# Differential attention and pooling block followed by routed and shared expert MLPs

A Trainium2 kernel in raw Bass, and a series of changes to it. Each change is traced through the code, then its result is given.

The kernel runs attention and pooling over 512 tokens, routes each token to 8 of 64 experts, and then adds a shared expert and a final normalisation. The routed part is a loop over `nb` blocks of 128 slots: Pool gathers rows of `hbuf` into `xg` and scatters `ysb` to `ybuf`, the PE does the transposes and matmuls, ACT applies `Silu` and copies half of `pp[0]`, and DVE builds indices, forms `hmid` and copies `hTs` and the other half of `pp[0]`. SP streams expert weights through four slots of `ring`. Each engine runs its own instruction stream, so every hand-over of a buffer between engines is ordered by a counting semaphore, with compute steps adding 1 and DMAs adding 16. `s_hm`, `s_hte`, `s_yeA` and `s_yeD` each get one increment before the block loop, so block b's own increment brings them to b + 2.

## The inputs

The reference program's inputs, by name, type and shape:

~~~text
x: float32 [1, 512, 1024]
c: float32 [1, 1024]
ctx: float32 [1, 256, 1024]
c_ctx: float32 [1024]
w_ada: float32 [1, 1024, 6144]
b_ada: float32 [1, 6144]
g_pre_mix: float32 [1, 1024]
g_post_mix: float32 [1, 1024]
g_pre_ffn: float32 [1, 1024]
g_post_ffn: float32 [1, 1024]
w_in: float32 [1, 1024, 2048]
lambda_q1: float32 [1, 64]
lambda_k1: float32 [1, 64]
lambda_q2: float32 [1, 64]
lambda_k2: float32 [1, 64]
g_subln: float32 [1, 128]
w_pool: float32 [1, 4, 128, 128]
b_pool: float32 [1, 512]
pool_scale: float32 [1, 512]
w_out: float32 [1, 1024, 1024]
w_router: float32 [1, 1024, 64]
router_bias: float32 [1, 64]
w_e_gate: float32 [1, 64, 1024, 256]
w_e_up: float32 [1, 64, 1024, 256]
w_e_down: float32 [1, 64, 256, 1024]
w_sh_gate: float32 [1, 1024, 256]
w_sh_up: float32 [1, 1024, 256]
w_sh_down: float32 [1, 256, 1024]
~~~

## The kernel

This version passes the check below. Parts that the changes do not touch are left out, as marked.

~~~python
from contextlib import ExitStack
import concourse.bass as bass
import numpy as np
from concourse import mybir
F32 = mybir.dt.float32
I32 = mybir.dt.int32
U32 = mybir.dt.uint32
ALU = mybir.AluOpType
ACT = mybir.ActivationFunctionType
AX = mybir.AxisListType.X
P = 128
D = 1024
KD = D // P
T = 512
NT = T // P
CTX = 256
NC_ = CTX // P
KEYS = CTX + T
NKEY = KEYS // P
HEADS = 4
E = 64
TOPK = 8
F = 256
FJ = F // P
GRID_W = 64
EPS = 1e-6
LAM_INIT = 0.2
SCALE = 64 ** -0.5
ROUTED_SCALE = 2.5
WINDOWS = (2, 4, 8, 16)
FAR = 8192.0
MAXB = E + T * TOPK // P
EW = 3 * KD * F
IOTA = 640
PAD = 8
TP = T + 2 * PAD
C_ID = 0
C_ROPE = C_ID + P
C_TRI = C_ROPE + 2 * T
C_ONE = C_TRI + P
C_IOTA = C_ONE + P
C_JLT = C_IOTA + IOTA
C_TOK = C_JLT + 64
C_TOK8 = C_TOK + NT
C_PART = C_TOK8 + NT
C_FAC = C_PART + 1
C_EPS = C_FAC + 64
NCONST = C_EPS + 1
def constants():
    c = np.zeros((P, NCONST), np.float32)
    p = np.arange(P)
# ... lines 52 to 54 left out
    t = np.arange(T)
    pos = np.where((f // 32 == 0)[:, None], (t // GRID_W)[None], (t % GRID_W)[None]).astype(np.float32)
    angle = (pos * freqs[f % 16][:, None]).astype(np.float32)
    c[:, C_ROPE:C_ROPE + T] = np.cos(angle)
    c[:, C_ROPE + T:C_ROPE + 2 * T] = np.sin(angle) * np.where(f % 32 < 16, -1.0, 1.0)[:, None]
    c[:, C_TRI:C_TRI + P] = p[:, None] < p[None]
    c[:, C_ONE:C_ONE + P] = 1.0
    c[:, C_IOTA:C_IOTA + IOTA] = np.arange(IOTA)
    c[:, C_JLT:C_JLT + 64] = (np.arange(8)[None] < np.arange(8)[:, None]).reshape(1, 64)
    for a in range(NT):
        c[:, C_TOK + a] = a * P + p - FAR
# ... lines 66 to 68 left out
    for g, w in enumerate(WINDOWS):
        for side, ts in enumerate((range(8), range(T - 8, T))):
            for i, tt in enumerate(ts):
                fac[g, side, i] = w / (min(tt + w - w // 2, T) - max(tt - w // 2, 0))
    c[:, C_FAC:C_FAC + 64] = fac.reshape(1, 64)
    c[:, C_EPS] = EPS
    return c
def build(nc, a, hbuf, ybuf, out):
    with ExitStack() as ctx:
        def sb(name, shape, dt=F32):
            return ctx.enter_context(nc.sbuf_tensor(name, shape, dt))
        def sem(name):
            return ctx.enter_context(nc.semaphore(name))
        ring = sb("ring", [P, 4 * EW])
        actT = sb("actT", [P, 6144])
        xres = sb("xres", [P, NT, D])
        cst = sb("cst", [P, NCONST])
        heads = sb("heads", [P, 10240])
        rows = sb("rows", [P, 4096])
        vec = sb("vec", [P, 256])
        lamv = sb("lamv", [P, 4, 64])
        tab = sb("tab", [1, 448], I32)
        ntab = sb("ntab", [1, 1], I32)
        slotf = sb("slotf", [P, 4])
        gidx = sb("gidx", [P, 1], U32)
        sidx = sb("sidx", [P, 1], U32)
        pp = [ctx.enter_context(nc.psum_tensor(f"pp{i}", [P, 1024], F32)) for i in range(4)]
        ident = cst[:, C_ID:C_ID + P]
        ones = cst[:, C_ONE:C_ONE + P]
        w_in = ring[:, 0:16384].rearrange("p (k n) -> p k n", k=KD)
        wa0 = ring[:, 16384:24576].rearrange("p (k n) -> p k n", k=KD)
# ... lines 100 to 222 left out
        s_yrs = sem("y_rms")
        s_x1 = sem("x1_ready")
        s_hrs = sem("h_rms")
        s_h = sem("h_ready")
        s_htp = sem("h_transposed")
        s_hte0 = sem("hT_evacuated")
        s_lg = sem("router_logits")
# ... lines 230 to 237 left out
        s_sf = sem("slot_values_kept")
        s_gi = sem("gather_indices")
        s_gt = sem("gathered")
        s_xt = sem("block_transposed")
        s_xte = sem("block_evacuated")
        s_gu = sem("gate_up")
        s_sil = sem("block_silu")
        s_hm = sem("hidden")
        s_ht = sem("hidden_transposed")
        s_hte = sem("hidden_evacuated")
        s_si = sem("scatter_indices")
        s_dn = sem("down")
        s_yeA = sem("down_evacuated_act")
        s_yeD = sem("down_evacuated_dve")
        s_scat = sem("scattered")
        s_routed = sem("all_scattered")
        s_pinit = sem("buffers_cleared")
        s_yin = [sem(f"contributions_loaded{i}") for i in range(2)]
        s_comb = sem("contributions_summed")
        s_shp = sem("shared_gate_up")
        s_shs = sem("shared_silu")
        s_shm = sem("shared_hidden")
        s_shd = sem("shared_down")
        s_she = sem("shared_added")
        s_frs = sem("final_rms")
        s_fin = sem("final_ready")
        s_yfree = sem("y_buffer_free")
        s_pgo = sem("pool_passed")
        s_ca = sem("act_order")
        s_cd = sem("dve_order")
        block = ctx.enter_context(nc.Block())
        NSMALL = 12
        def kp(w, n):
            return w.rearrange("(p k) n -> p k n", k=n)
        @block.sync
        def _(sp):
# ... lines 274 to 281 left out
            for cc in range(8):
# ... lines 283 to 295 left out
                sp.dma_start(wac[cc % 2], wada[:, :, c0:c0 + 512]).then_inc(s_wac[cc % 2], 16)
            def load_expert(e, j):
                w = ring[:, j * EW:(j + 1) * EW]
                for s, name in enumerate(("w_e_gate", "w_e_up")):
                    sp.dma_start(w[:, s * KD * F:(s + 1) * KD * F],
                                 a[name][0, e].rearrange("(p k) f -> p (k f)", k=KD)).then_inc(s_we[j], 16)
                sp.dma_start(w[:, 2 * KD * F:], a["w_e_down"][0, e].rearrange("(p j) n -> p (j n)", j=FJ))\
                  .then_inc(s_we[j], 16)
            sp.wait_ge(s_adr, 8)
            load_expert(2, 2)
            load_expert(3, 3)
            sp.wait_ge(s_gac, 1)
            sp.dma_start(grow[:, 0, :], a["g_post_ffn"].to_broadcast([P, D])).then_inc(s_gpf, 16)
            sp.wait_ge(s_oT, HEADS)
            sp.dma_start(w_r, kp(a["w_router"][0], KD)).then_inc(s_wr, 16)
            sp.wait_ge(s_gac, 2)
            sp.dma_start(wsg, kp(a["w_sh_gate"][0], KD)).then_inc(s_wsh, 16)
            sp.dma_start(wsu, kp(a["w_sh_up"][0], KD)).then_inc(s_wsh, 16)
            sp.dma_start(wsd, a["w_sh_down"][0].rearrange("(j p) n -> p j n", p=P)).then_inc(s_wsh, 16)
            sp.wait_ge(s_y, NT)
            load_expert(0, 0)
            sp.wait_ge(s_fin, 1)
            load_expert(1, 1)
            sp.wait_ge(s_h, NT)
            sp.dma_start(brow, a["router_bias"].to_broadcast([P, E])).then_inc(s_rb, 16)
            sp.wait_ge(s_tab, 1)
            with sp.Fori(1, E // 4) as g:
                for j in range(4):
                    e = sp.snap(g * 4 + j)
                    done = sp.value_load(tab[0:1, bass.ds(e + (256 - 4), 1)], min_val=1, max_val=MAXB)
                    w = ring[:, j * EW:(j + 1) * EW]
                    srcs = [a["w_e_gate"][0, bass.ds(e, 1)].rearrange("a (p k) f -> p (a k f)", k=KD),
                            a["w_e_up"][0, bass.ds(e, 1)].rearrange("a (p k) f -> p (a k f)", k=KD),
                            a["w_e_down"][0, bass.ds(e, 1)].rearrange("a (p j) n -> p (a j n)", j=FJ)]
                    sp.wait_ge(s_dn, done)
                    for s in range(3):
                        sp.dma_start(w[:, s * KD * F:(s + 1) * KD * F], srcs[s]).then_inc(s_we[j], 16)
            sp.wait_ge(s_routed, 1)
            for t in range(NT):
                if t >= 2:
                    sp.wait_ge(s_comb, t - 1)
                sp.dma_start(yin[t % 2], ybuf[t * P * TOPK:(t + 1) * P * TOPK, :]
                             .rearrange("(p k) n -> p (k n)", k=TOPK)).then_inc(s_yin[t % 2], 16)
            for t in range(NT):
                sp.wait_ge(s_fin, t + 2)
                sp.dma_start(out[0, t * P:(t + 1) * P, :], acc[:, t, :]).then_inc(s_out, 16)
            sp.wait_ge(s_out, 16 * NT)
        @block.gpsimd
        def _(pool):
            pool.wait_ge(s_htp, NT)
            pool.wait_ge(s_hst, 16 * NT)
            pool.memset(xg, 0.0).then_inc(s_pinit, 1)
            pool.wait_ge(s_pinit, 1)
            nb = None
            def gather():
                pool.indirect_dma_start(xg, None, hbuf[:, :], bass.IndirectOffsetOnAxis(gidx[:, 0:1], 0),
                                        bounds_check=T - 1, oob_is_err=False).then_inc(s_gt, 16)
            pool.wait_ge(s_gi, 1)
            gather()
            pool.sem_inc(s_yfree, 1)
            nb = pool.value_load(ntab[0:1, 0:1], min_val=E, max_val=MAXB - 1)
            with pool.Fori(0, nb) as b:
                n1 = pool.snap(b + 1)
                n2 = pool.snap(b + 2)
                n16 = pool.snap(b * 16 + 16)
                pool.wait_ge(s_xt, n1)
                pool.wait_ge(s_gi, n2)
                pool.sem_inc(s_pgo, 1)
                gather()
                pool.wait_ge(s_yeA, n2)
                pool.wait_ge(s_yeD, n2)
                pool.wait_ge(s_si, n1)
                pool.sem_inc(s_pgo, 1)
                pool.indirect_dma_start(ybuf[:, :], bass.IndirectOffsetOnAxis(sidx[:, 0:1], 0), ysb, None,
                                        bounds_check=T * TOPK - 1, oob_is_err=False).then_inc(s_scat, 16)
                pool.wait_ge(s_scat, n16)
                pool.sem_inc(s_yfree, 1)
            n_gt = pool.snap(nb * 16 + 16)
            pool.wait_ge(s_gt, n_gt)
            pool.sem_inc(s_routed, 1)
        @block.scalar
        def _(act):
            order = [0]
            def then(ins):
                order[0] += 1
                ins.then_inc(s_ca, 1)
                act.wait_ge(s_ca, order[0])
            act.dma_start(cst[:], a["consts"]).then_inc(s_small, 16)
            act.dma_start(c2[:, 0, :], a["c"][0].rearrange("(p k) -> p k", k=KD)).then_inc(s_small, 16)
# ... lines 385 to 395 left out
            for t in range(NC_ + NT):
                if t == 0:
                    act.wait_ge(s_ctx, 16)
                if t == NC_:
                    act.wait_ge(s_x, 16)
                src = ctx_in[:, t, :] if t < NC_ else xres[:, t - NC_, :]
                then(act.activation(actT[:, 0:D], src, ACT.Square, accum_out=ssq[:, t:t + 1]))
            act.activation(rstd, ssq, ACT.Sqrt, scale=1.0 / D, bias=cst[:, C_EPS:C_EPS + 1]).then_inc(s_sq, 1)
            for t in range(NC_ + NT):
                act.wait_ge(s_tp, t + 1)
                dst = hcT[:, :, t * P:(t + 1) * P] if t < NC_ else hxT[:, :, (t - NC_) * P:(t - NC_ + 1) * P]
                act.copy(dst, pp[t % 2][:, :].rearrange("p (k t) -> p k t", k=KD)).then_inc(s_tev, 1)
            act.wait_ge(s_mod, 1)
            then(act.activation(dots, dots, ACT.Exp))
            act.sem_inc(s_sq, 1)
            for n in range(22):
                bank = pp[(n % 4) // 2][:, 512 * (n % 2):512 * (n % 2) + 512]
                act.wait_ge(s_ip, n + 1)
                if n < 4:
                    act.copy(kT[:, n, 0:CTX], bank[:, 0:CTX]).then_inc(s_ipe, 1)
                elif n < 12:
                    if n >= 6:
                        act.wait_ge(s_rope, n - 5)
                    act.copy(raw[:, n % 2, :], bank).then_inc(s_ipe, 1)
                elif n < 16:
                    act.copy(pT[:, n - 12, :], bank).then_inc(s_ipe, 1)
                else:
                    act.copy(vv[:, n - 16, :], bank).then_inc(s_ipe, 1)
            for u in range(16):
                act.wait_ge(s_nmx, u + 1)
# ... lines 426 to 431 left out
                if u >= 2:
                    act.wait_ge(s_o, u - 1)
                act.copy(aT[:, u % 2], pp[2][:, 0:KEYS].rearrange("p (c q) -> p c q", c=NKEY)).then_inc(s_aTe, 1)
                act.wait_ge(s_o, u + 1)
                then(act.copy(oall[:, u, :], pp[3][:, 0:P]))
                then(act.activation(junk[:, 0:P], oall[:, u, :], ACT.Square, accum_out=ossq[:, u:u + 1]))
                act.sem_inc(s_oe, 1)
            act.activation(orst, ossq, ACT.Sqrt, scale=1.0 / P, bias=cst[:, C_EPS:C_EPS + 1]).then_inc(s_ors, 1)
            for t in range(NT):
                act.wait_ge(s_y, t + 1)
                then(act.copy(y1[:, t, :], pp[t][:, :]))
                then(act.activation(junk, y1[:, t, :], ACT.Square, accum_out=yssq[:, t:t + 1]))
                act.activation(yrst[:, t:t + 1], yssq[:, t:t + 1], ACT.Sqrt, scale=1.0 / D,
                               bias=cst[:, C_EPS:C_EPS + 1]).then_inc(s_yrs, 1)
            for t in range(NT):
                act.wait_ge(s_x1, t + 1)
                then(act.activation(junk, xres[:, t, :], ACT.Square, accum_out=hssq[:, t:t + 1]))
                act.activation(hrst[:, t:t + 1], hssq[:, t:t + 1], ACT.Sqrt, scale=1.0 / D,
                               bias=cst[:, C_EPS:C_EPS + 1]).then_inc(s_hrs, 1)
            act.sem_inc(s_fin, 1)
            for t in range(NT):
                act.wait_ge(s_h, t + 1)
                act.dma_start(hbuf[t * P:(t + 1) * P, :], y1[:, t, :]).then_inc(s_hst, 16)
            for t in range(NT):
                act.wait_ge(s_htp, t + 1)
                act.copy(hT[:, :, t * P:(t + 1) * P], pp[t][:, :].rearrange("p (k t) -> p k t", k=KD))\
                   .then_inc(s_hte0, 1)
            act.wait_ge(s_lg, 1)
            act.activation(rt[:, 0, :], pp[0][:, 0:NT * E], ACT.Exp, scale=-1.0).then_inc(s_lge, 1)
            def evacuate_block(n):
                act.wait_ge(s_xt, n)
                act.copy(xT, pp[1][:, :].rearrange("p (k s) -> p k s", k=KD)).then_inc(s_xte, 1)
            evacuate_block(1)
            act.sem_inc(s_yeA, 1)
            act.wait_ge(s_tab, 1)
            nb = act.value_load(ntab[0:1, 0:1], min_val=E, max_val=MAXB - 1)
            with act.Fori(0, nb) as b:
                act.wait_ge(s_gu, b + 1)
                act.activation(sg, pp[2][:, 0:F], ACT.Silu).then_inc(s_sil, 1)
                evacuate_block(b + 2)
                act.wait_ge(s_dn, b + 1)
                act.wait_ge(s_yfree, b + 1)
                act.copy(ysb[:, 512:], pp[0][:, 512:]).then_inc(s_yeA, 1)
            for j in range(FJ):
                act.wait_ge(s_shp, j + 1)
                act.activation(sgs[:, j, :], pp[0][:, 512 * j:512 * j + 512], ACT.Silu).then_inc(s_shs, 1)
            for t in range(NT):
                act.wait_ge(s_she, t + 1)
                then(act.activation(heads[:, 6144:7168], acc[:, t, :], ACT.Square, accum_out=fssq[:, t:t + 1]))
                act.activation(frst[:, t:t + 1], fssq[:, t:t + 1], ACT.Sqrt, scale=1.0 / D,
                               bias=cst[:, C_EPS:C_EPS + 1]).then_inc(s_frs, 1)
        @block.tensor
        def _(pe):
# ... lines 485 to 504 left out
            for n in range(22):
# ... lines 506 to 508 left out
                for k in range(KD):
                    if n < 4:
                        o, l, r = bank[:, 0:CTX], w_in[:, k, 512 + n * P:512 + (n + 1) * P], hcT[:, k, :]
                    elif n < 16:
                        c0 = (n - 4) * P if n < 12 else 1536 + (n - 12) * P
                        o, l, r = bank, w_in[:, k, c0:c0 + P], hxT[:, k, :]
                    else:
# ... lines 516 to 526 left out
            for cc in range(8):
# ... lines 528 to 536 left out
                last.then_inc(s_adr, 1)
            def scores(u):
                h, qb = divmod(u, NT)
                if u:
                    pe.wait_ge(s_exp, 2 * u)
                for s in range(2):
                    for c0, n in ((0, 512), (512, 256)):
                        last = pe.matmul(pp[s][:, c0:c0 + n], qT[64 * s:64 * s + 64, h, qb * P:(qb + 1) * P],
                                         kT[64 * s:64 * s + 64, h, c0:c0 + n], start=True, stop=True)
                last.then_inc(s_sc, 1)
# ... lines 547 to 582 left out
            for t in range(NT):
                pe.wait_ge(s_h, t + 1)
                for k in range(KD):
                    last = pe.transpose(pp[t][:, k * P:(k + 1) * P], y1[:, t, k * P:(k + 1) * P], ident)
                last.then_inc(s_htp, 1)
            pe.wait_ge(s_wr, 16)
            pe.wait_ge(s_hte0, NT)
# ... lines 590 to 594 left out
            pe.wait_ge(s_sel, 1)
            for t in range(NT):
                for c in range(t + 1):
                    pe.matmul(pp[1][:, t * E:(t + 1) * E], ones if c < t else cst[:, C_TRI:C_TRI + P],
                              selt[:, c, :], start=(c == 0), stop=(c == t))
            for c in range(NT):
                last = pe.matmul(pp[1][:, 512:512 + E], ones, selt[:, c, :], start=(c == 0), stop=(c == NT - 1))
            last.then_inc(s_rk, 1)
            pe.wait_ge(s_bt, 1)
            for i in range(3):
                last = pe.matmul(pp[2][0:1, i * P:(i + 1) * P], btab[:, i:i + 1], ident, start=True, stop=True)
            last.then_inc(s_btr, 1)
            def slots(eb, n):
                pe.wait_ge(s_oh, n)
                for c in range(NT):
                    last = pe.matmul(pp[3][:, 0:4], oneh[:, c, :],
                                     rtab[:, c, :, :].rearrange("p e w -> p (e w)")[:, bass.ds(eb * 4, 4)],
                                     start=(c == 0), stop=(c == NT - 1))
                last.then_inc(s_im, 1)
            def transpose_block(gathered):
                pe.wait_ge(s_gt, gathered)
                for k in range(KD):
                    last = pe.transpose(pp[1][:, k * P:(k + 1) * P], xg[:, k * P:(k + 1) * P], ident)
                last.then_inc(s_xt, 1)
            pe.wait_ge(s_tab, 1)
            slots(pe.value_load(tab[0:1, 0:1], min_val=0, max_val=E - 1), 1)
            transpose_block(16)
            nb = pe.value_load(ntab[0:1, 0:1], min_val=E, max_val=MAXB - 1)
            wflat = ring[:, :]
            with pe.Fori(0, nb) as b:
                eb = pe.value_load(tab[0:1, bass.ds(b, 1)], min_val=0, max_val=E - 1)
                en = pe.value_load(tab[0:1, bass.ds(b + 1, 1)], min_val=0, max_val=E - 1)
                el = pe.value_load(tab[0:1, bass.ds(b + 320, 1)], min_val=3, max_val=E - 1)
                pe.wait_ge(s_sf, b + 1)
                slots(en, b + 2)
                for j in range(4):
                    pe.wait_ge(s_we[j], ((el + (4 - j)) // 4) * 48)
                w0 = pe.snap((eb % 4) * EW)
                pe.wait_ge(s_xte, b + 1)
                pe.wait_ge(s_hm, b + 1)
                gu = wflat[:, bass.ds(w0, 2 * KD * F)].rearrange("p (s k f) -> p s k f", s=2, k=KD)
                for k in range(KD):
                    last = pe.matmul(pp[2][:, 0:2 * F].rearrange("p (s f) -> p s f", s=2), xT[:, k, :], gu[:, :, k, :],
                                     start=(k == 0), stop=(k == KD - 1))
                last.then_inc(s_gu, 1)
                transpose_block(b * 16 + 32)
                pe.wait_ge(s_hm, b + 2)
                pe.wait_ge(s_hte, b + 1)
                for j in range(FJ):
                    last = pe.transpose(pp[2][:, 512 + j * P:512 + (j + 1) * P], hmid[:, j, :], ident)
                last.then_inc(s_ht, 1)
                pe.wait_ge(s_hte, b + 2)
                pe.wait_ge(s_yeA, b + 1)
                pe.wait_ge(s_yeD, b + 1)
                dn = wflat[:, bass.ds(w0 + 2 * KD * F, FJ * D)]
                for n in range(2):
                    for j in range(FJ):
                        last = pe.matmul(pp[0][:, 512 * n:512 * n + 512], hTs[:, j, :],
                                         dn[:, j * D + 512 * n:j * D + 512 * n + 512],
                                         start=(j == 0), stop=(j == FJ - 1))
                last.then_inc(s_dn, 1)
            pe.wait_ge(s_wsh, 48)
            pe.wait_ge(s_yeA, nb + 1)
            pe.wait_ge(s_yeD, nb + 1)
            pe.wait_ge(s_xte, nb + 1)
            for j in range(FJ):
                for s, w in enumerate((wsg, wsu)):
                    for k in range(KD):
                        last = pe.matmul(pp[s][:, 512 * j:512 * j + 512], w[:, k, j * P:(j + 1) * P], hT[:, k, :],
                                         start=(k == 0), stop=(k == KD - 1))
                last.then_inc(s_shp, 1)
            pe.wait_ge(s_shm, FJ)
            for t in range(NT):
# ... lines 668 to 675 left out
        def _(dve):
            order = [0]
            def then(ins):
                order[0] += 1
                ins.then_inc(s_cd, 1)
                dve.wait_ge(s_cd, order[0])
            dve.wait_ge(s_sq, 1)
            then(dve.reciprocal(rstd, rstd))
            for t in range(NC_ + NT):
                src = ctx_in[:, t, :] if t < NC_ else xres[:, t - NC_, :]
                if t >= 4:
                    dve.wait_ge(s_tp, t - 3)
                dve.tensor_scalar(xn[:, t % 4], src.rearrange("p (q k) -> p k q", k=KD), rstd[:, t:t + 1], None,
                                  ALU.mult).then_inc(s_xn, 1)
            for i in range(2):
# ... lines 691 to 751 left out
            dve.scalar_tensor_tensor(arow[:, 2], arow[:, 2], 1.0, grow[:, 1], ALU.add, ALU.mult).then_inc(s_gac, 1)
            dve.wait_ge(s_sq, 2)
            then(dve.tensor_tensor(lam, dots[:, 1:2], dots[:, 0:1], ALU.subtract))
            then(dve.tensor_scalar(lam, lam, LAM_INIT, None, ALU.subtract))
            for u in range(16):
# ... lines 757 to 759 left out
                then(last)
                dve.tensor_scalar(nmx, mx, -SCALE, None, ALU.mult).then_inc(s_nmx, 1)
                dve.wait_ge(s_exp, 2 * u + 2)
                then(dve.reciprocal(rl, lsum))
# ... lines 764 to 779 left out
            for t in range(NT):
                dve.wait_ge(s_yrs, t + 1)
                then(dve.reciprocal(yrst[:, t:t + 1], yrst[:, t:t + 1]))
                then(dve.scalar_tensor_tensor(y1[:, t, :], y1[:, t, :], yrst[:, t:t + 1], arow[:, 0],
                                              ALU.mult, ALU.mult))
                dve.tensor_tensor(xres[:, t, :], xres[:, t, :], y1[:, t, :], ALU.add).then_inc(s_x1, 1)
            for t in range(NT):
                dve.wait_ge(s_hrs, t + 1)
# ... lines 788 to 794 left out
            ex, bi, msk, tmp, inc = (rt[:, i, :].rearrange("p (c e) -> p c e", c=NT) for i in range(5))
            dve.wait_ge(s_hst, 16 * NT)
            dve.wait_ge(s_lge, 1)
            dve.wait_ge(s_rb, 16)
# ... lines 799 to 822 left out
            for t in range(NT):
                def spread(c0):
                    return tnb[:, c0 + t * 8:c0 + t * 8 + 8].rearrange("p (g a) -> p g a", a=1).to_broadcast([P, 8, 8])
                b3 = bi[:, t, :].rearrange("p (g j) -> p g j", g=8)
                then(dve.tensor_tensor(b3, b3, spread(64), ALU.mult))
                then(dve.tensor_tensor(b3, b3, spread(96), ALU.add))
                then(dve.max(m8[:, 0:8], bi[:, t, :]))
                then(dve.match_replace(out=msk[:, t, :], in_to_replace=m8[:, 0:8], in_values=bi[:, t, :],
                                       imm_value=3e38))
            then(dve.tensor_scalar(selt, msk, 2e38, None, ALU.is_ge))
            dve.sem_inc(s_sel, 1)
            then(dve.tensor_tensor(sct, sct, selt, ALU.mult))
            then(dve.tensor_reduce(rsum, sct, AX, ALU.add))
            then(dve.reciprocal(rsum, rsum))
            for t in range(NT):
# ... lines 838 to 840 left out
                then(dve.tensor_tensor(inc[:, t, :], inc[:, t, :], selt[:, t, :], ALU.subtract))
                then(dve.tensor_scalar(rtab[:, t, :, 1], inc[:, t, :], cst[:, C_TOK8 + t:C_TOK8 + t + 1], None,
                                       ALU.add))
                then(dve.tensor_scalar(rtab[:, t, :, 0], ones[:, 0:E], cst[:, C_TOK + t:C_TOK + t + 1], None,
                                       ALU.mult))
                then(dve.memset(rtab[:, t, :, 3], 0.0))
            dve.wait_ge(s_rk, 1)
            then(dve.tensor_scalar(tmp, pp[1][:, 0:NT * E].rearrange("p (c e) -> p c e", c=NT), 1.0, None, ALU.add))
            then(dve.tensor_tensor(tmp, tmp, selt, ALU.mult))
            then(dve.tensor_scalar(key, tmp, 1.0, None, ALU.subtract))
            nblk, cum, t64 = tnb[:, 0:64], tnb[:, 64:128], tnb[:, 128:192]
            then(dve.tensor_copy(t64, pp[1][:, 512:512 + E]))
            then(dve.tensor_scalar(nblk, t64, 128.5, 1.0, ALU.is_ge, ALU.add))
# ... lines 854 to 856 left out
            part = cst[:, C_PART:C_PART + 1]
            then(dve.tensor_scalar(t64, cum, part, None, ALU.is_le))
            then(dve.tensor_reduce(btab[:, 0:1], t64, AX, ALU.add))
            then(dve.tensor_tensor(t64, t64, nblk, ALU.mult))
            then(dve.tensor_reduce(btab[:, 1:2], t64, AX, ALU.add))
            then(dve.tensor_scalar(btab[:, 2:3], btab[:, 0:1], 63.5, 1000.0, ALU.is_ge, ALU.mult))
            then(dve.tensor_scalar(btab[:, 0:1], btab[:, 0:1], float(E - 1), None, ALU.min))
            then(dve.tensor_tensor(btab[:, 1:2], part, btab[:, 1:2], ALU.subtract))
            then(dve.scalar_tensor_tensor(btab[:, 1:2], btab[:, 1:2], float(P), btab[:, 2:3], ALU.mult, ALU.add))
            then(dve.tensor_scalar(btab[:, 1:2], btab[:, 1:2], 512.0, None, ALU.min))
            then(dve.tensor_scalar(btab[:, 2:3], btab[:, 0:1], 3.0, None, ALU.max))
            dve.sem_inc(s_bt, 1)
            dve.wait_ge(s_btr, 1)
            then(dve.tensor_copy(tab[0:1, 320:448], pp[2][0:1, 256:384]))
            then(dve.tensor_copy(tab[0:1, 0:256], pp[2][0:1, 0:256]))
            then(dve.tensor_copy(tab[0:1, 256:320], cum[0:1, :]))
            then(dve.tensor_copy(ntab[0:1, 0:1], cum[0:1, E - 1:E]))
            dve.sem_inc(s_tab, 1)
            def onehots(eb, r0):
                for c in range(NT):
                    last = dve.tensor_scalar(oneh[:, c, :], cst[:, bass.ds(r0 + C_IOTA, P)],
                                             key[:, c, bass.ds(eb, 1)], None, ALU.is_equal)
                last.then_inc(s_oh, 1)
            def block_of(b):
                return (dve.value_load(tab[0:1, bass.ds(b, 1)], min_val=0, max_val=E - 1),
                        dve.value_load(tab[0:1, bass.ds(b + P, 1)], min_val=0, max_val=512))
            def gather_index(n):
                dve.wait_ge(s_im, n)
                dve.tensor_scalar(gidx[:, 0:1], pp[3][:, 0:1], FAR, None, ALU.add).then_inc(s_gi, 1)
            for s in (s_hm, s_hte, s_yeD):
                dve.sem_inc(s, 1)
            onehots(*block_of(0))
            gather_index(1)
            dve.tensor_copy(slotf[:], pp[3][:, 0:4]).then_inc(s_sf, 1)
            onehots(*block_of(1))
            nb = dve.value_load(ntab[0:1, 0:1], min_val=E, max_val=MAXB - 1)
            with dve.Fori(0, nb) as b:
                e2, r2 = block_of(b + 2)
                dve.wait_ge(s_gt, b * 16 + 16)
                gather_index(b + 2)
                onehots(e2, r2)
                dve.wait_ge(s_sil, b + 1)
                dve.wait_ge(s_sf, b + 1)
                dve.scalar_tensor_tensor(hmid.rearrange("p j q -> p q j"), sg.rearrange("p (q j) -> p q j", j=FJ),
                                         slotf[:, 2:3], pp[2][:, F:2 * F].rearrange("p (q j) -> p q j", j=FJ),
                                         ALU.mult, ALU.mult).then_inc(s_hm, 1)
                dve.wait_ge(s_ht, b + 1)
                dve.tensor_copy(hTs, pp[2][:, 512:512 + F].rearrange("p (j q) -> p j q", j=FJ)).then_inc(s_hte, 1)
                dve.wait_ge(s_yfree, b + 1)
                dve.tensor_scalar(sidx[:, 0:1], slotf[:, 1:2], FAR, None, ALU.add).then_inc(s_si, 1)
                dve.wait_ge(s_si, b + 1)
                dve.tensor_copy(slotf[:], pp[3][:, 0:4]).then_inc(s_sf, 1)
                dve.wait_ge(s_dn, b + 1)
                dve.tensor_copy(ysb[:, 0:512], pp[0][:, 0:512]).then_inc(s_yeD, 1)
            for j in range(FJ):
                dve.wait_ge(s_shs, j + 1)
                dve.wait_ge(s_shp, j + 1)
                dve.tensor_tensor(hs[:, j, :], sgs[:, j, :], pp[1][:, 512 * j:512 * j + 512], ALU.mult)\
# ... lines 915 to 922 left out
            for t in range(NT):
                dve.wait_ge(s_frs, t + 1)
                then(dve.reciprocal(frst[:, t:t + 1], frst[:, t:t + 1]))
                then(dve.scalar_tensor_tensor(acc[:, t, :], acc[:, t, :], frst[:, t:t + 1], arow[:, 3],
                                              ALU.mult, ALU.mult))
                dve.tensor_tensor(acc[:, t, :], acc[:, t, :], xres[:, t, :], ALU.add).then_inc(s_fin, 1)
_INS = ["x", "c", "ctx", "c_ctx", "w_ada", "b_ada", "g_pre_mix", "g_post_mix", "g_pre_ffn", "g_post_ffn", "w_in",
        "lambda_q1", "lambda_k1", "lambda_q2", "lambda_k2", "g_subln", "w_pool", "b_pool", "pool_scale", "w_out",
        "w_router", "router_bias", "w_e_gate", "w_e_up", "w_e_down", "w_sh_gate", "w_sh_up", "w_sh_down"]
def kernel(**inputs):
    import concourse.bacc as bacc
    from concourse.bass_utils import run_bass_kernel_spmd as run
    nc = bacc.Bacc("TRN2", target_bir_lowering=False, num_devices=1)
    arrays, aps = {}, {}
    for name in _INS:
        arr = np.ascontiguousarray(inputs[name])
        arrays[f"in_{name}"] = arr
        aps[name] = nc.dram_tensor(f"in_{name}", arr.shape, mybir.dt.from_np(arr.dtype), kind="ExternalInput").ap()
    arrays["in_consts"] = constants()
    aps["consts"] = nc.dram_tensor("in_consts", (P, NCONST), F32, kind="ExternalInput").ap()
    out = nc.dram_tensor("out_y", (1, T, D), F32, kind="ExternalOutput").ap()
    hbuf = nc.dram_tensor("h_rows", (T, D), F32, kind="Internal").ap()
    ybuf = nc.dram_tensor("contributions", (T * TOPK, D), F32, kind="Internal").ap()
# ... lines 946 to 949 left out
~~~

## The check

Each version is built for the chip and then run in the instruction-level simulator with its race detector on. The run must end, and the outputs must be finite and agree with the reference within bounds. A version can fail by a data race (a PSUM bank conflict among them), a semaphore race, a deadlock, NaN or inf, wrong values, a read of memory that it has not written, or a refusal by the build. The simulator fills memory that was never written with NaN and refuses most reads of bytes that still belong to an earlier tile.

## Change 1, to the kernel above

~~~diff
--- before.py
+++ after.py
@@ -638,14 +638,14 @@
                                      start=(k == 0), stop=(k == KD - 1))
                 last.then_inc(s_gu, 1)
                 transpose_block(b * 16 + 32)
-                pe.wait_ge(s_hm, b + 2)
-                pe.wait_ge(s_hte, b + 1)
+                pe.wait_ge(s_hm, b + 1)
+                pe.wait_ge(s_hte, b)
                 for j in range(FJ):
                     last = pe.transpose(pp[2][:, 512 + j * P:512 + (j + 1) * P], hmid[:, j, :], ident)
                 last.then_inc(s_ht, 1)
-                pe.wait_ge(s_hte, b + 2)
-                pe.wait_ge(s_yeA, b + 1)
-                pe.wait_ge(s_yeD, b + 1)
+                pe.wait_ge(s_hte, b + 1)
+                pe.wait_ge(s_yeA, b)
+                pe.wait_ge(s_yeD, b)
                 dn = wflat[:, bass.ds(w0 + 2 * KD * F, FJ * D)]
                 for n in range(2):
                     for j in range(FJ):
@@ -654,8 +654,8 @@
                                          start=(j == 0), stop=(j == FJ - 1))
                 last.then_inc(s_dn, 1)
             pe.wait_ge(s_wsh, 48)
-            pe.wait_ge(s_yeA, nb + 1)
-            pe.wait_ge(s_yeD, nb + 1)
+            pe.wait_ge(s_yeA, nb)
+            pe.wait_ge(s_yeD, nb)
             pe.wait_ge(s_xte, nb + 1)
             for j in range(FJ):
                 for s, w in enumerate((wsg, wsu)):
~~~

In the PE's block loop and just after it, the waits on `s_hm` and `s_hte` before the `hmid` transposes, and on `s_hte`, `s_yeA` and `s_yeD` before later matmuls, each drop by one. Two things are to be checked: whether `hmid` and `hTs` hold the current block's values when the PE reads them, and whether `pp[0]` has been fully evacuated before the PE overwrites it.

DVE raises `s_hm` and `s_hte` once in `for s in (s_hm, s_hte, s_yeD):`, so block b's `hmid` write brings `s_hm` to b + 2. In block 0 `pe.wait_ge(s_hm, b + 1)` asks for 1, which the initial increment already supplies. DVE writes `hmid` after `s_sil`, which follows the gate and up matmuls. From those matmuls the PE goes on through `transpose_block(b * 16 + 32)`, whose gather waits for `s_xt` at b + 1, raised by the transposes before that, and for `gather_index(b + 2)`, issued by DVE ahead of the `hmid` write. Nothing orders that write before the transposes, so DVE can write `hmid` against PE reads it never waited for. The `hTs` wait for 1 is met early in the same way.

`s_yeA` and `s_yeD` also start at 1 and end at `nb + 1`. The waits for `nb` after the loop leave the last block's copies out of `pp[0]` uncovered.

Within an iteration DVE writes `hmid` before `hTs`, and `pp[0]` is first reused in block 1. The race on `hmid` in block 0 is therefore met first.

Verdict: it fails with a data race.

Result: the version failed with a data race.

~~~text
RaceCondition: Single-core race (core 0)
WRITE(heads) without proper synchronization with prior op READ(heads) which is PE instruction #870, but this WRITE is only synchronized with PE instructions through #861.
Prior Instruction I-1926 :  PE Matmult wait:S[hidden_evacuated]>=R[PE_PE___fori_1743_i_snap_1746] out=[dt.float32@pp2_set+512:[[1024, 128], [1, 128]]] in=[dt.float32@cst_set:[[2186, 128], [1, 128]], dt.float32@heads_set+9472:[[10240, 128], [1, 128]]] start_tensor_calc=True stop_tensor_calc=True is_transpose=True tile_size=(128, 128) tile_position=(0, 0) 
[cut]
~~~

## Change 2, to the kernel above

~~~diff
--- before.py
+++ after.py
@@ -643,9 +643,9 @@
                 for j in range(FJ):
                     last = pe.transpose(pp[2][:, 512 + j * P:512 + (j + 1) * P], hmid[:, j, :], ident)
                 last.then_inc(s_ht, 1)
-                pe.wait_ge(s_hte, b + 2)
-                pe.wait_ge(s_yeA, b + 1)
-                pe.wait_ge(s_yeD, b + 1)
+                pe.wait_ge(s_hte, b + 1)
+                pe.wait_ge(s_yeA, b)
+                pe.wait_ge(s_yeD, b)
                 dn = wflat[:, bass.ds(w0 + 2 * KD * F, FJ * D)]
                 for n in range(2):
                     for j in range(FJ):
@@ -654,8 +654,8 @@
                                          start=(j == 0), stop=(j == FJ - 1))
                 last.then_inc(s_dn, 1)
             pe.wait_ge(s_wsh, 48)
-            pe.wait_ge(s_yeA, nb + 1)
-            pe.wait_ge(s_yeD, nb + 1)
+            pe.wait_ge(s_yeA, nb)
+            pe.wait_ge(s_yeD, nb)
             pe.wait_ge(s_xte, nb + 1)
             for j in range(FJ):
                 for s, w in enumerate((wsg, wsu)):
~~~

The PE's waits on `s_hte`, `s_yeA` and `s_yeD` before the down matmuls, and on `s_yeA` and `s_yeD` after the loop, each drop by one. Two things are to be checked: whether both halves of `pp[0]` have been copied to `ysb` before the PE writes there again, and whether `hTs` holds the current block's transposed hidden values when the down matmuls read it.

ACT raises `s_yeA` by `act.sem_inc(s_yeA, 1)` and DVE raises `s_yeD` once before its loop, so the last block's copies to `ysb` bring both to `nb + 1`. After the loop the PE asks only for `nb`, which is reached with those copies outstanding. `pe.wait_ge(s_xte, nb + 1)` does not cover them, because ACT issues that evacuation ahead of its last copy from `pp[0]`. The shared-expert matmuls can overwrite values not yet copied.

`s_hte` also starts at 1, and block 0's `hTs` copy brings it to 2. In block 0 `pe.wait_ge(s_hte, b + 1)` asks for 1 and passes at once. DVE's copy into `hTs` waits for `s_ht`, raised by the last `hmid` transpose, and the PE goes straight from that transpose to the down matmuls that read `hTs[:, j, :]`. Copy and matmuls follow the same event with nothing between them, so DVE can write `hTs` while the PE reads it.

This happens in block 0, long before the loop ends, so the race on `hTs` is met first.

Verdict: it fails with a data race.

Result: the version failed with a data race.

~~~text
RaceCondition: Single-core race (core 0)
WRITE(heads) without proper synchronization with prior op READ(heads) which is PE instruction #874, but this WRITE is only synchronized with PE instructions through #871.
Prior Instruction I-1951 :  PE Matmult out=[dt.float32@pp0_set+512:[[1024, 128], [1, 512]]] in=[dt.float32@ring_set:R[PE_tmp_1949][[24576, 128], [1, 512]], dt.float32@heads_set+9728:[[10240, 128], [1, 128]]] start_tensor_calc=True stop_tensor_calc=False tile_size=(128, 128) tile_position=(0, 0) 
Current Instruction I-2955 : DVE TensorCopy wait:S[hidden_transposed]>=R[DVE_tmp_2949] out=[dt.float32@heads_set+9728:[[10240, 128], [1, 256]]] in=[dt.float32@pp2_set+512:[[1024, 128], [1, 256]]]  update:S[hidden_evacuated]++1
~~~

## Change 3, to the kernel above

~~~diff
--- before.py
+++ after.py
@@ -362,15 +362,15 @@
                 pool.wait_ge(s_gi, n2)
                 pool.sem_inc(s_pgo, 1)
                 gather()
-                pool.wait_ge(s_yeA, n2)
-                pool.wait_ge(s_yeD, n2)
+                pool.wait_ge(s_yeA, n1)
+                pool.wait_ge(s_yeD, n1)
                 pool.wait_ge(s_si, n1)
                 pool.sem_inc(s_pgo, 1)
                 pool.indirect_dma_start(ybuf[:, :], bass.IndirectOffsetOnAxis(sidx[:, 0:1], 0), ysb, None,
                                         bounds_check=T * TOPK - 1, oob_is_err=False).then_inc(s_scat, 16)
-                pool.wait_ge(s_scat, n16)
-                pool.sem_inc(s_yfree, 1)
+            n_scat = pool.snap(nb * 16)
             n_gt = pool.snap(nb * 16 + 16)
+            pool.wait_ge(s_scat, n_scat)
             pool.wait_ge(s_gt, n_gt)
             pool.sem_inc(s_routed, 1)
         @block.scalar
~~~

Pool's in-loop wait on `s_scat` and increment of `s_yfree` are removed, a single `s_scat` wait follows the loop, and the `s_yeA` and `s_yeD` waits before the scatter use `n1` instead of `n2`. Two things are to be checked: whether both halves of `ysb` hold the current block when the scatter reads them, and whether `s_yfree` reaches every value that ACT and DVE wait for.

`s_yeA` starts with one increment from `act.sem_inc(s_yeA, 1)`, and `s_yeD` with one from DVE's loop over `(s_hm, s_hte, s_yeD)`; block 0's copies bring them to 2. In block 0 Pool asks for `n1`, which is 1, so both waits pass before either copy. The remaining wait, on `s_si`, needs DVE's `sidx` write, and DVE issues that ahead of `dve.wait_ge(s_dn, b + 1)` and its copy into `ysb[:, 0:512]`. The first scatter can thus be reading `ysb` when DVE writes it. DVE has waited for nothing that the scatter signals: its `s_yfree` wait for 1 is met by Pool's increment before the loop.

That increment is now the only one `s_yfree` receives. In block 1 ACT and DVE wait for 2, and `nb` is at least `E`, 64, so block 1 is run. DVE would stop before raising `s_si` to 2, and Pool would stall on its wait for that value.

That deadlock lies in block 1. The race on `ysb` occurs in block 0 and is met first.

Verdict: it fails with a data race.

Result: the version failed with a data race.

~~~text
RaceCondition: Single-core race (core 0)
WRITE(heads) without proper synchronization with prior op READ(heads) that updates scattered to 16, but this WRITE only waited on scattered >= 0. The prior op is SDMA packets on SWDGE queue 0 (qPoolDynamic) engines 0,1,2,3,4,5,6,7,8,9,10,11,12,13,14,15 (#2 on engine 0).
Prior Instruction I-270 :  PL DMACopy out=[dt.float32@contributions_set:[[1024, 4096], [1, 1024]]] in=[dt.float32@heads_set+8192:[[10240, 128], [1, 1024]], dt.uint32@sidx_set:[[1, 128], [1, 1]], R[Pool_val_4095_268]] queue=qPoolDynamic mode=Copy oob_is_err=False cce_op=AluOpType.bypass single_packet=False ant_dge_precooked=False  update:S[scattered]+=16
[cut]
~~~

## Change 4, to the kernel above

~~~diff
--- before.py
+++ after.py
@@ -624,14 +624,13 @@
             with pe.Fori(0, nb) as b:
                 eb = pe.value_load(tab[0:1, bass.ds(b, 1)], min_val=0, max_val=E - 1)
                 en = pe.value_load(tab[0:1, bass.ds(b + 1, 1)], min_val=0, max_val=E - 1)
-                el = pe.value_load(tab[0:1, bass.ds(b + 320, 1)], min_val=3, max_val=E - 1)
                 pe.wait_ge(s_sf, b + 1)
                 slots(en, b + 2)
                 for j in range(4):
-                    pe.wait_ge(s_we[j], ((el + (4 - j)) // 4) * 48)
+                    pe.wait_ge(s_we[j], ((eb + (4 - j)) // 4) * 48)
                 w0 = pe.snap((eb % 4) * EW)
                 pe.wait_ge(s_xte, b + 1)
-                pe.wait_ge(s_hm, b + 1)
+                pe.wait_ge(s_hm, b)
                 gu = wflat[:, bass.ds(w0, 2 * KD * F)].rearrange("p (s k f) -> p s k f", s=2, k=KD)
                 for k in range(KD):
                     last = pe.matmul(pp[2][:, 0:2 * F].rearrange("p (s f) -> p s f", s=2), xT[:, k, :], gu[:, :, k, :],
~~~

The PE no longer loads `el`; its `s_we` waits are computed from `eb`, and its `s_hm` wait before the gate and up matmuls drops from `b + 1` to `b`. Two things are to be checked: whether the weights of expert `eb` have fully landed in `ring` before the matmuls read them, and whether DVE has finished reading `pp[2]` before the PE overwrites it.

Every load of an expert issues three DMAs of 16 on `s_we[j]`, so the q-th load into a slot ends at 48q. For j = eb % 4, `(eb + (4 - j)) // 4` equals eb // 4 + 1: expert 0 waits for 48 on slot 0, expert 5 for 96 on slot 1. `w0` selects only that slot. SP refills a slot with expert e after `sp.wait_ge(s_dn, done)`, where `done` counts the blocks through expert e - 4, and the last of those blocks waited on `s_we` for the slot's previous load to land. Later increments cannot fill the count, so 48q means that the weights have landed.

`s_hm` starts at 1, and block b - 1's `hmid` write brings it to b + 1. The PE already passed that value in its previous trip, at `pe.wait_ge(s_hm, b + 2)` before the `hmid` transposes. The `hmid` instruction reads `pp[2][:, F:2 * F]` and itself waited for `s_sil`, so ACT's read of `pp[2][:, 0:F]` has ended too. In block 0 the earlier `btab` rows in `pp[2]` were copied to `tab` before `s_tab`, which the PE awaits.

Verdict: it passes the check.

Result: the version passed the check.

## Change 5, on top of change 4

~~~diff
--- before.py
+++ after.py
@@ -87,7 +87,7 @@
         rows = sb("rows", [P, 4096])
         vec = sb("vec", [P, 256])
         lamv = sb("lamv", [P, 4, 64])
-        tab = sb("tab", [1, 448], I32)
+        tab = sb("tab", [1, 384], I32)
         ntab = sb("ntab", [1, 1], I32)
         slotf = sb("slotf", [P, 4])
         gidx = sb("gidx", [P, 1], U32)
@@ -261,7 +261,6 @@
         s_she = sem("shared_added")
         s_frs = sem("final_rms")
         s_fin = sem("final_ready")
-        s_yfree = sem("y_buffer_free")
         s_pgo = sem("pool_passed")
         s_ca = sem("act_order")
         s_cd = sem("dve_order")
@@ -352,25 +351,23 @@
                                         bounds_check=T - 1, oob_is_err=False).then_inc(s_gt, 16)
             pool.wait_ge(s_gi, 1)
             gather()
-            pool.sem_inc(s_yfree, 1)
             nb = pool.value_load(ntab[0:1, 0:1], min_val=E, max_val=MAXB - 1)
             with pool.Fori(0, nb) as b:
                 n1 = pool.snap(b + 1)
                 n2 = pool.snap(b + 2)
-                n16 = pool.snap(b * 16 + 16)
                 pool.wait_ge(s_xt, n1)
                 pool.wait_ge(s_gi, n2)
                 pool.sem_inc(s_pgo, 1)
                 gather()
-                pool.wait_ge(s_yeA, n2)
-                pool.wait_ge(s_yeD, n2)
+                pool.wait_ge(s_yeA, n1)
+                pool.wait_ge(s_yeD, n1)
                 pool.wait_ge(s_si, n1)
                 pool.sem_inc(s_pgo, 1)
                 pool.indirect_dma_start(ybuf[:, :], bass.IndirectOffsetOnAxis(sidx[:, 0:1], 0), ysb, None,
                                         bounds_check=T * TOPK - 1, oob_is_err=False).then_inc(s_scat, 16)
-                pool.wait_ge(s_scat, n16)
-                pool.sem_inc(s_yfree, 1)
+            n_scat = pool.snap(nb * 16)
             n_gt = pool.snap(nb * 16 + 16)
+            pool.wait_ge(s_scat, n_scat)
             pool.wait_ge(s_gt, n_gt)
             pool.sem_inc(s_routed, 1)
         @block.scalar
@@ -462,7 +459,6 @@
                 act.wait_ge(s_xt, n)
                 act.copy(xT, pp[1][:, :].rearrange("p (k s) -> p k s", k=KD)).then_inc(s_xte, 1)
             evacuate_block(1)
-            act.sem_inc(s_yeA, 1)
             act.wait_ge(s_tab, 1)
             nb = act.value_load(ntab[0:1, 0:1], min_val=E, max_val=MAXB - 1)
             with act.Fori(0, nb) as b:
@@ -470,7 +466,7 @@
                 act.activation(sg, pp[2][:, 0:F], ACT.Silu).then_inc(s_sil, 1)
                 evacuate_block(b + 2)
                 act.wait_ge(s_dn, b + 1)
-                act.wait_ge(s_yfree, b + 1)
+                act.wait_ge(s_scat, b * 16)
                 act.copy(ysb[:, 512:], pp[0][:, 512:]).then_inc(s_yeA, 1)
             for j in range(FJ):
                 act.wait_ge(s_shp, j + 1)
@@ -601,7 +597,7 @@
                 last = pe.matmul(pp[1][:, 512:512 + E], ones, selt[:, c, :], start=(c == 0), stop=(c == NT - 1))
             last.then_inc(s_rk, 1)
             pe.wait_ge(s_bt, 1)
-            for i in range(3):
+            for i in range(2):
                 last = pe.matmul(pp[2][0:1, i * P:(i + 1) * P], btab[:, i:i + 1], ident, start=True, stop=True)
             last.then_inc(s_btr, 1)
             def slots(eb, n):
@@ -637,14 +633,14 @@
                                      start=(k == 0), stop=(k == KD - 1))
                 last.then_inc(s_gu, 1)
                 transpose_block(b * 16 + 32)
-                pe.wait_ge(s_hm, b + 2)
-                pe.wait_ge(s_hte, b + 1)
+                pe.wait_ge(s_hm, b + 1)
+                pe.wait_ge(s_hte, b)
                 for j in range(FJ):
                     last = pe.transpose(pp[2][:, 512 + j * P:512 + (j + 1) * P], hmid[:, j, :], ident)
                 last.then_inc(s_ht, 1)
-                pe.wait_ge(s_hte, b + 2)
-                pe.wait_ge(s_yeA, b + 1)
-                pe.wait_ge(s_yeD, b + 1)
+                pe.wait_ge(s_hte, b + 1)
+                pe.wait_ge(s_yeA, b)
+                pe.wait_ge(s_yeD, b)
                 dn = wflat[:, bass.ds(w0 + 2 * KD * F, FJ * D)]
                 for n in range(2):
                     for j in range(FJ):
@@ -653,8 +649,8 @@
                                          start=(j == 0), stop=(j == FJ - 1))
                 last.then_inc(s_dn, 1)
             pe.wait_ge(s_wsh, 48)
-            pe.wait_ge(s_yeA, nb + 1)
-            pe.wait_ge(s_yeD, nb + 1)
+            pe.wait_ge(s_yeA, nb)
+            pe.wait_ge(s_yeD, nb)
             pe.wait_ge(s_xte, nb + 1)
             for j in range(FJ):
                 for s, w in enumerate((wsg, wsu)):
@@ -863,10 +859,8 @@
             then(dve.tensor_tensor(btab[:, 1:2], part, btab[:, 1:2], ALU.subtract))
             then(dve.scalar_tensor_tensor(btab[:, 1:2], btab[:, 1:2], float(P), btab[:, 2:3], ALU.mult, ALU.add))
             then(dve.tensor_scalar(btab[:, 1:2], btab[:, 1:2], 512.0, None, ALU.min))
-            then(dve.tensor_scalar(btab[:, 2:3], btab[:, 0:1], 3.0, None, ALU.max))
             dve.sem_inc(s_bt, 1)
             dve.wait_ge(s_btr, 1)
-            then(dve.tensor_copy(tab[0:1, 320:448], pp[2][0:1, 256:384]))
             then(dve.tensor_copy(tab[0:1, 0:256], pp[2][0:1, 0:256]))
             then(dve.tensor_copy(tab[0:1, 256:320], cum[0:1, :]))
             then(dve.tensor_copy(ntab[0:1, 0:1], cum[0:1, E - 1:E]))
@@ -882,8 +876,6 @@
             def gather_index(n):
                 dve.wait_ge(s_im, n)
                 dve.tensor_scalar(gidx[:, 0:1], pp[3][:, 0:1], FAR, None, ALU.add).then_inc(s_gi, 1)
-            for s in (s_hm, s_hte, s_yeD):
-                dve.sem_inc(s, 1)
             onehots(*block_of(0))
             gather_index(1)
             dve.tensor_copy(slotf[:], pp[3][:, 0:4]).then_inc(s_sf, 1)
@@ -901,7 +893,7 @@
                                          ALU.mult, ALU.mult).then_inc(s_hm, 1)
                 dve.wait_ge(s_ht, b + 1)
                 dve.tensor_copy(hTs, pp[2][:, 512:512 + F].rearrange("p (j q) -> p j q", j=FJ)).then_inc(s_hte, 1)
-                dve.wait_ge(s_yfree, b + 1)
+                dve.wait_ge(s_scat, b * 16)
                 dve.tensor_scalar(sidx[:, 0:1], slotf[:, 1:2], FAR, None, ALU.add).then_inc(s_si, 1)
                 dve.wait_ge(s_si, b + 1)
                 dve.tensor_copy(slotf[:], pp[3][:, 0:4]).then_inc(s_sf, 1)
~~~

The initial increments of `s_hm`, `s_hte`, `s_yeA` and `s_yeD` go with their waits lowered to match, `s_yfree` is replaced by waits on `s_scat`, and the `tab` section from 320 on is dropped. Two things are to be checked: whether every wait on those four semaphores names the intended block, and whether `ysb` and `sidx` are rewritten only after the scatter reading them has completed.

With no initial increment left, block b's `hmid` write, `hTs` copy and two `ysb` copies bring `s_hm`, `s_hte`, `s_yeA` and `s_yeD` to b + 1. The PE asks for `s_hm` at b before gate and up, which is the previous block's read of `pp[2]`, and at b + 1 before transposing `hmid`. It asks for `s_hte` at b before rewriting the transposes' bank and at b + 1 before reading `hTs`. It asks for `s_yeA` and `s_yeD` at b before the down matmuls and at `nb` after the loop. Pool's `n1` names the current copies.

Each scatter adds 16. ACT waits for `b * 16` before its half of `ysb`; DVE waits for it before `sidx`, and its own half follows. Scatter b is issued only behind `s_yeA`, `s_yeD` and `s_si` at b + 1, so at most one is in flight, and `b * 16` means that all earlier ones completed.

In `tab`, block indices stay at or below 224 and SP reads 256 to 315, all inside 384.

Verdict: it passes the check.

Result: the version passed the check.
